# Second-half rework of the trunk: Strassen pair set, slot budget, wider weight splits, Vector-engine operand sums, accumulating residual writes

A Trainium2 kernel in Tile, reviewed for correctness before it was run.

## The reference

~~~python
import jax, jax.numpy as jnp
from jax import lax
import numpy as np
D_MODEL = 2048
BATCH = 1
SEQ = 256
DEPTH = 2
GRID_W = 64
MLA_HEADS = 8
Q_LORA = 512
KV_LORA = 512
QK_NOPE = 128
QK_ROPE = 64
V_HEAD = 128
ROPE_THETA = 10000.0
Q_BLOCK = 128
NA_HEADS = 8
NA_HEAD_DIM = 128
NA_KH = 8
NA_KW = 16
D_FF = 4 * D_MODEL
EPS = 1e-6
MLA_W = MLA_HEADS * V_HEAD
NA_W = NA_HEADS * NA_HEAD_DIM
IN_WIDTHS = (Q_LORA, KV_LORA, QK_ROPE, NA_W, NA_W, NA_W, D_MODEL, D_MODEL)
IN_SPLITS = tuple(int(v) for v in np.cumsum(IN_WIDTHS)[:-1])
IN_TOTAL = int(sum(IN_WIDTHS))
kernel_name = "hybrid_mla_natten_sqrelu_encoder"
def rmsnorm(x, g):
    xf = x.astype(jnp.float32)
    y = xf * lax.rsqrt(jnp.mean(xf * xf, axis=-1, keepdims=True) + EPS)
    return (y * g.astype(jnp.float32)).astype(x.dtype)
def rope(x, cos, sin):
    x1, x2 = jnp.split(x, 2, axis=-1)
    return jnp.concatenate([x1 * cos - x2 * sin, x2 * cos + x1 * sin], axis=-1)
def mla_attention(q_nope, q_pe, k_nope, k_pe, v):
    B, S, H, _ = q_nope.shape
    nblk = S // Q_BLOCK
    scale = (QK_NOPE + QK_ROPE) ** -0.5
    qn_b = q_nope.reshape(B, nblk, Q_BLOCK, H, QK_NOPE).transpose(1, 0, 2, 3, 4)
    qp_b = q_pe.reshape(B, nblk, Q_BLOCK, H, QK_ROPE).transpose(1, 0, 2, 3, 4)
    def block(args):
        qn, qp = args
        s = (jnp.einsum('bqhd,bkhd->bhqk', qn, k_nope)
             + jnp.einsum('bqhd,bkd->bhqk', qp, k_pe)).astype(jnp.float32) * scale
        p = jax.nn.softmax(s, axis=-1).astype(v.dtype)
        return jnp.einsum('bhqk,bkhd->bqhd', p, v)
    out = lax.map(block, (qn_b, qp_b))
    return out.transpose(1, 0, 2, 3, 4).reshape(B, S, H * V_HEAD)
def neighbourhood_attention(q, k, v, rpb):
    B, S, H, d = q.shape
    rows = S // GRID_W
    kh = min(NA_KH, rows)
    r = jnp.arange(rows)
    row_start = jnp.clip(r - kh // 2, 0, rows - kh)
    row_idx = row_start[:, None] + jnp.arange(kh)[None, :]
    c = jnp.arange(GRID_W)
    col_start = jnp.clip(c - NA_KW // 2, 0, GRID_W - NA_KW)
    col_ok = (c[None, :] >= col_start[:, None]) & (c[None, :] < col_start[:, None] + NA_KW)
    qg = q.reshape(B, rows, GRID_W, H, d)
    kg = k.reshape(B, rows, GRID_W, H, d)[:, row_idx]
    vg = v.reshape(B, rows, GRID_W, H, d)[:, row_idx]
    s = jnp.einsum('brqhd,brikhd->brhqik', qg, kg).astype(jnp.float32) * (d ** -0.5)
    dy = row_idx - r[:, None] + (NA_KH - 1)
    dx = jnp.clip(c[None, :] - c[:, None], -(NA_KW - 1), NA_KW - 1) + (NA_KW - 1)
    bias = rpb.astype(jnp.float32)[:, dy][..., dx]
    bias = bias.transpose(1, 0, 3, 2, 4)
    s = jnp.where(col_ok[:, None, :], s + bias[None], -jnp.inf)
    p = jax.nn.softmax(s.reshape(B, rows, H, GRID_W, kh * GRID_W), axis=-1)
    p = p.reshape(B, rows, H, GRID_W, kh, GRID_W).astype(v.dtype)
    out = jnp.einsum('brhqik,brikhd->brqhd', p, vg)
    return out.reshape(B, S, H * d)
def setup_inputs(seed: int = 0) -> dict:
    key = jax.random.key(seed)
    ks = jax.random.split(key, 16)
    f32 = jnp.float32
    def w(k, shape, fan_in):
        return jax.random.normal(k, shape, f32) * fan_in ** -0.5
    def gain(k, shape):
        return 1.0 + 0.01 * jax.random.normal(k, shape, f32)
    return {
        "x": jax.random.normal(ks[0], (BATCH, SEQ, D_MODEL), f32),
        "norm_mix": gain(ks[1], (DEPTH, D_MODEL)),
        "w_in": w(ks[2], (DEPTH, D_MODEL, IN_TOTAL), D_MODEL),
        "norm_qa": gain(ks[3], (DEPTH, Q_LORA)),
        "w_uq": w(ks[4], (DEPTH, Q_LORA, MLA_HEADS * (QK_NOPE + QK_ROPE)), Q_LORA),
        "norm_kva": gain(ks[5], (DEPTH, KV_LORA)),
        "w_ukv": w(ks[6], (DEPTH, KV_LORA, MLA_HEADS * (QK_NOPE + V_HEAD)), KV_LORA),
        "rpb": 0.02 * jax.random.normal(ks[7], (DEPTH, NA_HEADS, 2 * NA_KH - 1, 2 * NA_KW - 1), f32),
        "w_o_mla": w(ks[8], (DEPTH, MLA_W, D_MODEL), MLA_W),
        "w_o_na": w(ks[9], (DEPTH, NA_W, D_MODEL), NA_W),
        "w_out": w(ks[10], (DEPTH, D_MODEL, D_MODEL), D_MODEL),
        "norm_mlp": gain(ks[11], (DEPTH, D_MODEL)),
        "w_ff1": w(ks[12], (DEPTH, D_MODEL, D_FF), D_MODEL),
        "w_ff2": w(ks[13], (DEPTH, D_FF, D_MODEL), D_FF),
        "norm_final": gain(ks[14], (D_MODEL,)),
    }
def reference(x, norm_mix, w_in, norm_qa, w_uq, norm_kva, w_ukv, rpb, w_o_mla, w_o_na,
              w_out, norm_mlp, w_ff1, w_ff2, norm_final):
    B, S, _ = x.shape
    pos = jnp.arange(S, dtype=jnp.float32)
    inv_freq = 1.0 / (ROPE_THETA ** (jnp.arange(0, QK_ROPE, 2, dtype=jnp.float32) / QK_ROPE))
    ang = pos[:, None] * inv_freq[None, :]
    cos = jnp.cos(ang).astype(x.dtype)
    sin = jnp.sin(ang).astype(x.dtype)
    for l in range(DEPTH):
        u = rmsnorm(x, norm_mix[l])
        proj = u @ w_in[l]
        c_q, c_kv, k_pe, q_na, k_na, v_na, gate_a, gate_b = jnp.split(proj, IN_SPLITS, axis=-1)
        q = (rmsnorm(c_q, norm_qa[l]) @ w_uq[l]).reshape(B, S, MLA_HEADS, QK_NOPE + QK_ROPE)
        kv = (rmsnorm(c_kv, norm_kva[l]) @ w_ukv[l]).reshape(B, S, MLA_HEADS, QK_NOPE + V_HEAD)
        q_nope, q_pe = q[..., :QK_NOPE], q[..., QK_NOPE:]
        k_nope, v = kv[..., :QK_NOPE], kv[..., QK_NOPE:]
        q_pe = rope(q_pe, cos[:, None, :], sin[:, None, :])
        k_pe = rope(k_pe, cos, sin)
        y_a = mla_attention(q_nope, q_pe, k_nope, k_pe, v) @ w_o_mla[l]
        hs = (B, S, NA_HEADS, NA_HEAD_DIM)
        y_b = neighbourhood_attention(q_na.reshape(hs), k_na.reshape(hs), v_na.reshape(hs), rpb[l]) @ w_o_na[l]
        merged = jax.nn.sigmoid(gate_a) * y_a + jax.nn.sigmoid(gate_b) * y_b
        x = x + merged @ w_out[l]
        h = rmsnorm(x, norm_mlp[l]) @ w_ff1[l]
        x = x + jnp.square(jax.nn.relu(h)) @ w_ff2[l]
    return rmsnorm(x, norm_final)
_drawn_inputs = setup_inputs
def setup_inputs(seed=0):
    import zlib
    import numpy as np
    out = dict(_drawn_inputs(seed))
    spreads = {}
    factors = {'norm_mix': 8.0,
     'norm_qa': 8.0,
     'norm_kva': 8.0,
     'rpb': 8.0,
     'norm_mlp': 4.886,
     'norm_final': 5.589}
    for name, (base, spread) in spreads.items():
        noise = np.random.default_rng([zlib.crc32(name.encode()), seed]).standard_normal(out[name].shape)
        drawn = base * np.exp(spread * noise) if base else spread * noise
        out[name] = __import__('jax').numpy.asarray(drawn.astype(out[name].dtype))
    for name, factor in factors.items():
        out[name] = (out[name] * factor).astype(out[name].dtype)
    return out
~~~

## The kernel before

This version passed the check below.

~~~python
from contextlib import ExitStack
import concourse.bass as bass
import concourse.tile as tile
from concourse import mybir
from concourse.masks import make_identity
from concourse._compat import with_exitstack
F32 = mybir.dt.float32
F32R = mybir.dt.float32r
AF = mybir.ActivationFunctionType
ALU = mybir.AluOpType
AX = mybir.AxisListType
P = 128
S = 256
D = 2048
DEPTH = 2
LORA = 512
HEADS = 8
NOPE, ROPE, VD = 128, 64, 128
GRID_W = 64
NA_KH, NA_KW = 8, 16
EPS = 1e-6
NEG = -1.0e30
RPB_W = 2 * NA_KW - 1
NC = D // P
C_Q, C_KV, C_KPE, C_QN, C_KN, C_VN, C_GA, C_GB = 0, 512, 1024, 1088, 2112, 3136, 4160, 6208
MLA_SCALE = float((NOPE + ROPE) ** -0.5)
NA_SCALE = float(128 ** -0.5)
G_MIX, G_MLP, G_QA, G_KVA, G_ALL = 0, 2 * NC, 4 * NC, 4 * NC + 8, 4 * NC + 16
NSLOT, SMALL, RBUFS, HBUFS = 44, 8, 3, 4
SPAIRS = (0, 1, 3, 5, 7)
SPACING, LAG1, LAG2 = 6, 13, 3
@with_exitstack
def trunk(ctx: ExitStack, tc: tile.TileContext, x, w_in, w_uq, w_ukv, rpb, w_o_mla, w_o_na,
          w_out, w_ff1, w_ff2, gains, gain_fin, cos, sin, turns, halves, mask, out):
    nc = tc.nc
    const = ctx.enter_context(tc.tile_pool(name="const", bufs=1))
    slots = ctx.enter_context(tc.tile_pool(name="slots", bufs=NSLOT))
    keep = ctx.enter_context(tc.tile_pool(name="keep", bufs=2))
    psum = ctx.enter_context(tc.tile_pool(name="psum", bufs=8, space=bass.MemoryType.PSUM))
    tmp = wpool = None
    hbufs, smalls = HBUFS, SMALL
    def bank():
        return psum.tile([P, 512], F32, tag="bank", name="bank", bufs=8)
    abank = bank
    def pair():
        return slots.tile([P, 512], F32R, tag="slot", name="pair")
    def wide():
        return slots.tile([P, 512], F32, tag="slot", name="wide")
    def small():
        return tmp.tile([P, S], F32, tag="small", name="small", bufs=smalls)
    ident = const.tile([P, P], F32, name="ident")
    make_identity(nc, ident)
    ones = const.tile([P, P], F32, name="ones")
    nc.gpsimd.memset(ones, 1.0)
    mhalf = const.tile([P, 2], F32, name="mhalf")
    nc.gpsimd.memset(mhalf, -0.5)
    g_sb = const.tile([P, G_ALL], F32, name="g_sb")
    nc.scalar.dma_start(g_sb, gains)
    cos_sb = const.tile([P, S], F32, name="cos_sb")
    nc.gpsimd.dma_start(cos_sb, cos)
    sin_sb = const.tile([P, S], F32, name="sin_sb")
    nc.gpsimd.dma_start(sin_sb, sin)
    turn = const.tile([P, P], F32, name="turn")
    nc.gpsimd.dma_start(turn, turns)
    half = const.tile([P, 2], F32, name="half")
    nc.gpsimd.dma_start(half, halves)
    mask_sb = const.tile([P, GRID_W], F32, name="mask_sb")
    nc.gpsimd.dma_start(mask_sb, mask)
    xt = [const.tile([P, D], F32, name=f"xt{t}") for t in range(2)]
    pending, queued, clock = [], [], [0, -100]
    def tick():
        clock[0] += 1
        for i, (ready, gen) in enumerate(pending):
            if ready <= clock[0]:
                advance(i)
                return
        if queued and clock[0] - clock[1] >= SPACING:
            clock[1] = clock[0]
            pending.append((clock[0], queued.pop(0)))
            advance(len(pending) - 1)
    def advance(i):
        gen = pending[i][1]
        lag = next(gen, None)
        if lag is None:
            pending.pop(i)
        else:
            pending[i] = (clock[0] + lag, gen)
    def drain():
        while pending or queued:
            if pending:
                clock[0] = max(clock[0], pending[0][0])
            tick()
    def start(gen, lag):
        pending.append((clock[0] + lag, gen))
    def have(acts, k):
        while acts[k] is None:
            advance(min(range(len(pending)), key=lambda i: pending[i][0]))
        return acts[k]
    def split(dst, src, scale=1.0):
        nc.scalar.activation(dst[:, :S], src, AF.Copy, scale=scale)
        if isinstance(scale, float) and scale == 1.0:
            nc.vector.tensor_tensor(dst[:, S:], src, dst[:, :S].bitcast(F32), op=ALU.subtract)
        else:
            nc.vector.scalar_tensor_tensor(dst[:, S:], src, scale, dst[:, :S].bitcast(F32),
                                           op0=ALU.mult, op1=ALU.subtract)
    def weights(w, nk, c0, n, before=None):
        step = 2 if before else 4
        for k0 in range(0, nk, 2):
            if before:
                before(k0)
            if k0 % step == 0:
                raw = wpool.tile([P, 2048], F32, tag="raw", name="raw", bufs=RBUFS)
                raw = raw[:, :step * n].rearrange("p (k n) -> p k n", n=n)
                nc.sync.dma_start(raw, w[k0 * P:(k0 + step) * P, c0:c0 + n].rearrange("(k p) n -> p k n", p=P))
            hi = wpool.tile([P, 1024], F32R, tag="hi", name="hi", bufs=hbufs)
            lo = wpool.tile([P, 1024], F32R, tag="lo", name="lo", bufs=hbufs)
            hi, lo = (t[:, :2 * n].rearrange("p (k n) -> p k n", n=n) for t in (hi, lo))
            src = raw[:, k0 % step:k0 % step + 2]
            nc.scalar.copy(hi, src)
            nc.vector.tensor_tensor(lo, src, hi.bitcast(F32), op=ALU.subtract)
            yield k0, hi, lo
    def weights_twice(w, nk, c0, n):
        raw = wpool.tile([P, 2048], F32, tag="raw", name="raw", bufs=RBUFS)
        raw = raw[:, :nk * n].rearrange("p (k n) -> p k n", n=n)
        nc.sync.dma_start(raw, w[:nk * P, c0:c0 + n].rearrange("(k p) n -> p k n", p=P))
        for k0 in range(0, nk, 8):
            hi = wpool.tile([P, 1024], F32R, tag="hi", name="hi", bufs=hbufs)
            lo = wpool.tile([P, 1024], F32R, tag="lo", name="lo", bufs=hbufs)
            hi, lo = (t.rearrange("p (k e n) -> p k e n", e=2, n=n) for t in (hi, lo))
            src = raw[:, k0:k0 + 8]
            for e in range(2):
                nc.scalar.copy(hi[:, :, e], src)
                nc.vector.tensor_tensor(lo[:, :, e], src, hi[:, :, e].bitcast(F32), op=ALU.subtract)
            hi, lo = (t.rearrange("p k e n -> p k (e n)") for t in (hi, lo))
            yield k0, hi, lo
    def mm_b(ps, wh, wl, a, first, last):
        nc.tensor.matmul(ps, wh, a, start=first, stop=False)
        nc.tensor.matmul(ps[:, :S], wl, a[:, :S], start=False, stop=last)
    def mm_a(ps, a, t, wh, wl, first, last):
        nc.tensor.matmul(ps, a[:, t * P:(t + 1) * P], wh, start=first, stop=False)
        nc.tensor.matmul(ps, a[:, t * P:(t + 1) * P], wl, start=False, stop=False)
        nc.tensor.matmul(ps, a[:, S + t * P:S + (t + 1) * P], wh, start=False, stop=last)
    def mm_3(ps, ah, al, bh, bl, first, last):
        nc.tensor.matmul(ps, ah, bh, start=first, stop=False)
        nc.tensor.matmul(ps, ah, bl, start=False, stop=False)
        nc.tensor.matmul(ps, al, bh, start=False, stop=last)
    def whole(ps):
        h = small()
        nc.scalar.copy(h, ps[:, S:])
        t = small()
        nc.vector.tensor_tensor(t, ps[:, :S], h, op=ALU.add)
        return t
    def gemm_a(w, c0, acts, evac):
        nk = len(acts)
        ps = [bank() for _ in range(2)]
        for k0, wh, wl in weights(w, nk, c0, 512):
            for t in range(2):
                for k in range(k0, k0 + 2):
                    mm_a(ps[t], have(acts, k), t, wh[:, k - k0], wl[:, k - k0], k == 0, k == nk - 1)
                tick()
        for t in range(2):
            evac(t, ps[t])
    def gemm_b(w, c0, acts, evac, before=None, ahead=None):
        nk = len(acts)
        ps = [bank() for _ in range(4)]
        for k0, wh, wl in weights(w, nk, c0, 512, before):
            for m in range(4):
                ms = slice(m * P, (m + 1) * P)
                for k in range(2):
                    mm_b(ps[m], wh[:, k, ms], wl[:, k, ms], have(acts, k0 + k), k0 + k == 0, k0 + k == nk - 1)
                tick()
        if ahead:
            ahead()
        for m in range(4):
            evac(m, ps[m])
    def rows_of(col):
        dg = [keep.tile([P, P], F32, tag="diag", name="diag", bufs=4) for _ in range(2)]
        for t in range(2):
            nc.vector.tensor_scalar_mul(dg[t], ident, col[:, t:t + 1])
        yield 5
        pb = abank()
        for t in range(2):
            nc.tensor.matmul(pb[:, t * P:(t + 1) * P], ones, dg[t], start=True, stop=True)
        row = keep.tile([P, S], F32, tag="rrow", name="rrow", bufs=4)
        nc.vector.tensor_copy(row, pb[:, :S])
        return row
    def root(v, width, name):
        nc.vector.tensor_scalar(v, v, 1.0 / width, EPS, op0=ALU.mult, op1=ALU.add)
        col = keep.tile([P, 2], F32, tag="rcol", name=name, bufs=6)
        nc.gpsimd.tensor_tensor(col, v, mhalf, op=ALU.pow)
        return col
    class Norm:
        def __init__(self, width):
            self.width, self.acc = width, None
        def add(self, t):
            if self.acc is None:
                self.acc = tmp.tile([P, S], F32, tag="acc", name="acc", bufs=2)
                nc.scalar.activation(self.acc, t, AF.Square)
                return
            sq = small()
            nc.scalar.activation(sq, t, AF.Square)
            nc.gpsimd.tensor_tensor(self.acc, self.acc, sq, op=ALU.add)
        def scales(self):
            ps = abank()
            for t in range(2):
                nc.tensor.matmul(ps[:, 2 * t:2 * t + 2], self.acc[:, t * P:(t + 1) * P], ones[:, :2],
                                 start=True, stop=True)
            v = keep.tile([P, 2], F32, tag="var", name="var", bufs=2)
            nc.vector.tensor_copy(v, ps[:, 0:4:2])
            self.col = root(v, self.width, "col")
            self.row = yield from rows_of(self.col)
    class RowNorm:
        def __init__(self):
            self.sums = keep.tile([P, 2, 4], F32, tag="sums", name="sums", bufs=2)
        def add(self, t, c4):
            junk = keep.tile([P, 512], F32, tag="junk", name="junk", bufs=1)
            nc.scalar.activation(junk, xt[t][:, c4 * 512:(c4 + 1) * 512], AF.Square,
                                 accum_out=self.sums[:, t, c4:c4 + 1])
        def scale(self):
            v = keep.tile([P, 2], F32, tag="var", name="var", bufs=2)
            nc.vector.tensor_reduce(v, self.sums, axis=AX.X, op=ALU.add)
            self.col = root(v, D, "col")
        def scales(self):
            self.scale()
            self.half = keep.tile([P, 2], F32, tag="rcol", name="half", bufs=6)
            nc.vector.tensor_scalar_mul(self.half, self.col, 0.5)
            self.row = yield from rows_of(self.col)
    def operand(f, strassen):
        a11, a21, a12, a22, s1, s2, s3, s4 = (f[:, i] for i in range(8))
        if strassen:
            nc.gpsimd.tensor_tensor(s1, a21, a22, op=ALU.add)
            nc.gpsimd.tensor_tensor(s2, s1, a11, op=ALU.subtract)
            nc.gpsimd.tensor_tensor(s4, a12, s2, op=ALU.subtract)
            nc.gpsimd.tensor_tensor(s3, a21, a11, op=ALU.subtract)
        hi, lo = [], []
        for i in range(0, 8 if strassen else 4, 4):
            src = f[:, i:i + 4].rearrange("p a q -> p (a q)")
            h, lw = pair(), pair()
            nc.scalar.copy(h, src)
            nc.vector.tensor_tensor(lw, src, h.bitcast(F32), op=ALU.subtract)
            hi += [h[:, i * P:(i + 1) * P] for i in range(4)]
            lo += [lw[:, i * P:(i + 1) * P] for i in range(4)]
        return hi, lo
    def turned_pair(src, c, dst, j):
        tp = abank()
        for i in range(2):
            for t in range(2):
                nc.tensor.transpose(tp[:, (2 * i + t) * P:(2 * i + t + 1) * P],
                                    src(t)[:, (2 * c + i) * P:(2 * c + i + 1) * P], ident)
        f = tmp.tile([P, 8, P], F32, tag="f", name="f", bufs=2)
        nc.scalar.activation(f[:, :4].rearrange("p a q -> p (a q)"), tp, AF.Copy, scale=0.5)
        dst[j] = operand(f, j in SPAIRS)
        return
        yield
    def gemm_s(w, c0, acts, evac):
        n = len(acts)
        b = {}
        count = {}
        total = {i: 0 for i in range(1, 9)}
        for j in range(n):
            for i in (range(1, 8) if j in SPAIRS else (2, 3, 4, 4 + 4)):
                total[i] += 3 if j in SPAIRS else 6
        def mm3(i, ah, al, wh, wl):
            if i not in b:
                b[i], count[i] = bank(), 0
            for x, y in ((ah, wh), (ah, wl), (al, wh)):
                count[i] += 1
                nc.tensor.matmul(b[i], x, y, start=count[i] == 1, stop=count[i] == total[i])
        def half(src):
            hi = wpool.tile([P, 1024], F32R, tag="hi", name="hi", bufs=hbufs)[:, :src.shape[-1]]
            lo = wpool.tile([P, 1024], F32R, tag="lo", name="lo", bufs=hbufs)[:, :src.shape[-1]]
            nc.scalar.copy(hi, src)
            nc.vector.tensor_tensor(lo, src, hi.bitcast(F32), op=ALU.subtract)
            return [(hi[:, i:i + 512], lo[:, i:i + 512]) for i in range(0, src.shape[-1], 512)]
        for j in range(n):
            raw = wpool.tile([P, 2048], F32, tag="raw", name="raw", bufs=RBUFS)
            nc.sync.dma_start(raw.rearrange("p (k n) -> p k n", n=1024),
                              w[2 * j * P:(2 * j + 2) * P, c0:c0 + 1024].rearrange("(k p) n -> p k n", p=P))
            if j not in SPAIRS:
                for k in range(2):
                    left, right = half(raw[:, k * 1024:(k + 1) * 1024])
                    ah, al = have(acts, j)
                    for i, t, side in ((2, 0, right), (3, 0, left), (4, 1, right), (8, 1, left)):
                        mm3(i, ah[2 * k + t], al[2 * k + t], *side)
                        if t:
                            tick()
                continue
            b12, b11, b22, b21 = (raw[:, i:i + 512] for i in range(0, 2048, 512))
            t13 = wpool.tile([P, 1024], F32, tag="t", name="t13", bufs=4)
            nc.gpsimd.tensor_tensor(t13.rearrange("p (a n) -> p a n", a=2),
                                    b12.rearrange("p (a n) -> p a n", a=1).to_broadcast([P, 2, 512]),
                                    raw[:, 512:1536].rearrange("p (a n) -> p a n", a=2), op=ALU.subtract)
            t24 = wpool.tile([P, 1024], F32, tag="t", name="t24", bufs=4)
            nc.gpsimd.tensor_tensor(t24[:, :512], b22, t13[:, :512], op=ALU.subtract)
            nc.vector.tensor_tensor(t24[:, 512:], b21, t24[:, :512], op=ALU.subtract)
            w11, w22 = half(raw[:, 512:1536])
            w21, = half(b21)
            w1, w3 = half(t13)
            w2, w4 = half(t24)
            (a11, _, a12, a22, s1, s2, s3, s4), low = have(acts, j)
            (l11, _, l12, l22, r1, r2, r3, r4) = low
            mm3(1, a11, l11, *w11)
            mm3(2, a12, l12, *w21)
            tick()
            mm3(3, s4, r4, *w22)
            mm3(5, s1, r1, *w1)
            tick()
            mm3(7, s3, r3, *w3)
            mm3(6, s2, r2, *w2)
            tick()
            mm3(4, a22, l22, *w4)
        evac(b)
    def turned(src, c4, dst, scale):
        for c in range(0, 4, 2):
            tp = abank()
            for i in range(2):
                for t in range(2):
                    nc.tensor.transpose(tp[:, (2 * i + t) * P:(2 * i + t + 1) * P],
                                        src(t)[:, (c + i) * P:(c + i + 1) * P], ident)
            for i in range(2):
                a = pair()
                split(a, tp[:, i * S:(i + 1) * S], scale(4 * c4 + c + i))
                dst[4 * c4 + c + i] = a
            yield 1
    def turned_x(c4, dst, g0):
        return turned(lambda t: xt[t][:, c4 * 512:(c4 + 1) * 512], c4, dst, lambda c: g_sb[:, g0 + c:g0 + c + 1])
    def normed(norm, src, g):
        a = pair()
        split(a, src, g_sb[:, g:g + 1])
        norm.add(src)
        return a
    def rope(t, put):
        pr = abank()[:, :S]
        nc.tensor.matmul(pr, turn, t, start=True, stop=True)
        u = small()
        nc.vector.tensor_tensor(u, pr, sin_sb, op=ALU.mult)
        nc.vector.tensor_tensor(t, t, cos_sb, op=ALU.mult)
        nc.vector.tensor_tensor(t, t, u, op=ALU.add)
        put(t)
        return
        yield
    def softmax_pv(s, scale, vt, j, put):
        nmx = tmp.tile([P, 2], F32, tag="nmx", name="nmx", bufs=4)
        nc.vector.tensor_reduce(nmx, s, axis=AX.X, op=ALU.max, negate=True)
        if scale != 1.0:
            nms = tmp.tile([P, 2], F32, tag="nmx", name="nms", bufs=4)
            nc.vector.tensor_scalar_mul(nms, nmx, scale)
            nmx = nms
        p = tmp.tile([P, 2, S], F32, tag="sp", name="p", bufs=3)
        sm = tmp.tile([P, 2], F32, tag="sm", name="sm", bufs=4)
        for b in range(2):
            nc.scalar.activation(p[:, b], s[:, b], AF.Exp, bias=nmx[:, b:b + 1], scale=scale,
                                 accum_out=sm[:, b:b + 1])
        inv = tmp.tile([P, 2], F32, tag="inv", name="inv", bufs=4)
        nc.vector.reciprocal(inv, sm)
        for b in range(2):
            nc.vector.tensor_scalar_mul(p[:, b], p[:, b], inv[:, b:b + 1])
        yield LAG1
        pt = abank().rearrange("p (k q) -> p k q", k=2)
        for k in range(2):
            for b in range(2):
                nc.tensor.transpose(pt[:, k, b * P:(b + 1) * P], p[:, b, k * P:(k + 1) * P], ident)
        pp = tmp.tile([P, 2, 512], F32R, tag="pp", name="pp", bufs=2)
        nc.scalar.copy(pp[:, :, :S], pt)
        nc.vector.tensor_tensor(pp[:, :, S:], pt, pp[:, :, :S].bitcast(F32), op=ALU.subtract)
        yield LAG2
        po = abank()[:, :S]
        js = slice(j * P, (j + 1) * P)
        for k in range(2):
            mm_3(po, vt[k][0][:, js], vt[k][1][:, js], pp[:, k, :S], pp[:, k, S:], k == 0, k == 1)
        o = pair()
        split(o, po)
        put(o)
    def values(ps, col, t):
        vh = slots.tile([P, 512], F32R, tag="slot", name="vh")
        vl = slots.tile([P, 512], F32R, tag="slot", name="vl")
        nc.scalar.activation(vh, ps, AF.Copy, scale=col[:, t:t + 1])
        nc.vector.scalar_tensor_tensor(vl, ps, col[:, t:t + 1], vh.bitcast(F32),
                                       op0=ALU.mult, op1=ALU.subtract)
        return vh, vl
    def to_pair(norm, dst):
        def evac(m, ps):
            t = whole(ps)
            nc.vector.tensor_tensor(t, t, norm.row, op=ALU.mult)
            dst[m] = pair()
            split(dst[m], t)
        return evac
    def na_head(l, h, q, k, vt, put):
        mb = tmp.tile([P, 6, GRID_W], F32, tag="mb", name="mb", bufs=2)
        for e in range(2):
            src = rpb[l, h, 5 - e]
            nc.gpsimd.dma_start(
                mb[e * 64:(e + 1) * 64],
                bass.AP(tensor=src.tensor, offset=src.offset + 15,
                        ap=[[RPB_W - 1, GRID_W], [GRID_W * RPB_W, 6], [1, GRID_W]]))
        nc.gpsimd.tensor_tensor(mb, mb, mask_sb.rearrange("p (o k) -> p o k", o=1).to_broadcast(
            [P, 6, GRID_W]), op=ALU.add)
        ps_s = abank().rearrange("p (b k) -> p b k", b=2)
        for b in range(2):
            mm_3(ps_s[:, b], q[:, b * P:(b + 1) * P], q[:, S + b * P:S + (b + 1) * P],
                 k[:, :S], k[:, S:], True, True)
        s = tmp.tile([P, 2, S], F32, tag="sp", name="s", bufs=3)
        for b in range(2):
            nc.vector.scalar_tensor_tensor(
                s[:, b], ps_s[:, b], NA_SCALE, mb[:, 2 - 2 * b:6 - 2 * b].rearrange("p i k -> p (i k)"),
                op0=ALU.mult, op1=ALU.add)
        yield from softmax_pv(s, 1.0, vt, h % 4, put)
    def mla_head(h, qn, qr, kn, ke, vt, put):
        ps_s = abank().rearrange("p (b k) -> p b k", b=2)
        for b in range(2):
            bs, ls = slice(b * P, (b + 1) * P), slice(S + b * P, S + (b + 1) * P)
            mm_3(ps_s[:, b], qn[:, bs], qn[:, ls], kn[:, :S], kn[:, S:], True, False)
            mm_3(ps_s[:, b], qr[0][:, bs], qr[0][:, ls], ke[:, :S], ke[:, S:], False, True)
        yield from softmax_pv(ps_s, MLA_SCALE, vt, h % 2, put)
    def key_pe(ke):
        def put(t):
            for e in range(2):
                ke[e] = pair()
                split(ke[e], t, half[:, e:e + 1])
        return put
    def query_pe(qr):
        def put(t):
            qr[0] = pair()
            split(qr[0], t)
        return put
    def setter(dst, h):
        def put(o):
            dst[h] = o
        return put
    norm = RowNorm()
    xg = [None] * NC
    def load(c4):
        for t in range(2):
            queue = nc.sync if c4 == 0 else nc.scalar
            queue.dma_start(xt[t][:, c4 * 512:(c4 + 1) * 512], x[t * P:(t + 1) * P, c4 * 512:(c4 + 1) * 512])
    def enter(k0):
        if k0 == 0:
            load(0)
        if 2 <= k0 <= 6:
            load(k0 // 2)
        if k0 % 4 == 0:
            enter.gen = turned_x(k0 // 4, xg, G_MIX)
            for t in range(2):
                norm.add(t, k0 // 4)
        next(enter.gen)
    for l in range(DEPTH):
        half_a = ExitStack()
        hbufs, smalls = HBUFS, SMALL
        wpool = half_a.enter_context(tc.tile_pool(name="wpool", bufs=4, reuse_waits="tile"))
        tmp = half_a.enter_context(tc.tile_pool(name="tmp", bufs=2, reuse_waits="tile"))
        wi = w_in[l]
        mix = norm
        def scaled(mix=mix, first=l == 0):
            if first:
                start(mix.scales(), 0)
            if not hasattr(mix, "row"):
                drain()
        att_na, ke = [None] * HEADS, [None] * 2
        for g in range(2):
            qn, kn = [None] * 4, [None] * 4
            gemm_b(wi, C_QN + g * 512, xg, to_pair(mix, qn), enter if l == g == 0 else None,
                   scaled if g == 0 else None)
            gemm_b(wi, C_KN + g * 512, xg, to_pair(mix, kn))
            ps = [bank() for _ in range(2)]
            for k0, wh, wl in weights(wi, NC, C_VN + g * 512, 512):
                for t in range(2):
                    for k in range(k0, k0 + 2):
                        mm_a(ps[t], xg[k], t, wh[:, k - k0], wl[:, k - k0], k == 0, k == NC - 1)
                    tick()
                    tick()
            vt = [values(ps[t], mix.col, t) for t in range(2)]
            for j in range(4):
                h = g * 4 + j
                queued.append(na_head(l, h, qn[j], kn[j], vt, setter(att_na, h)))
        nq, nkv = Norm(LORA), Norm(LORA)
        cq, ckv = [None] * 4, [None] * 4
        def latent(dst, n, g0):
            def evac(m, ps):
                t = whole(ps)
                nc.vector.tensor_tensor(t, t, mix.row, op=ALU.mult)
                dst[m] = normed(n, t, g0 + m)
            return evac
        gemm_b(wi, C_Q, xg, latent(cq, nq, G_QA + 4 * l))
        start(nq.scales(), 10)
        gemm_b(wi, C_KV, xg, latent(ckv, nkv, G_KVA + 4 * l))
        start(nkv.scales(), 10)
        ps = bank()
        for k0, wh, wl in weights_twice(wi, NC, C_KPE, ROPE):
            for k in range(8):
                mm_b(ps, wh[:, k], wl[:, k], xg[k0 + k], k0 + k == 0, k0 + k == NC - 1)
        t = whole(ps)
        nc.vector.tensor_tensor(t, t, mix.row, op=ALU.mult)
        start(rope(t, key_pe(ke)), 4)
        part = {}
        def gate(th):
            def evac(t, ps):
                th[t] = tmp.tile([P, 512], F32, tag="th", name="th", bufs=4)
                nc.scalar.activation(th[t], ps, AF.Tanh, scale=mix.half[:, t:t + 1])
            return evac
        for c4 in range(4):
            th = [None] * 2
            def merge(t, ps):
                part[t, c4] = wide()
                nc.vector.scalar_tensor_tensor(part[t, c4], th[t], 1.0, ps, op0=ALU.add, op1=ALU.mult)
            gemm_a(wi, C_GB + c4 * 512, xg, gate(th))
            if c4 == 0:
                drain()
            gemm_a(w_o_na[l], c4 * 512, att_na, merge)
        att = [None] * HEADS
        for g in range(4):
            qn, kn, qr = [None] * 2, [None] * 2, [None]
            wk = [(wh[:, k], wl[:, k]) for _, wh, wl in weights(w_uq[l], 4, g * 384, 384) for k in range(2)]
            ps = bank()
            for k in range(4):
                mm_b(ps, wk[k][0][:, 2 * NOPE:], wk[k][1][:, 2 * NOPE:], cq[k], k == 0, k == 3)
            tick()
            t = whole(ps)
            nc.vector.tensor_tensor(t, t, nq.row, op=ALU.mult)
            start(rope(t, query_pe(qr)), 3)
            for m in range(2):
                ps = bank()
                ms = slice(m * NOPE, (m + 1) * NOPE)
                for k in range(4):
                    mm_b(ps, wk[k][0][:, ms], wk[k][1][:, ms], cq[k], k == 0, k == 3)
                    if k % 2:
                        tick()
                to_pair(nq, qn)(m, ps)
            wk = [(wh[:, k], wl[:, k]) for _, wh, wl in weights(w_ukv[l], 4, g * 512, 512) for k in range(2)]
            for m in range(2):
                ps = bank()
                ms = slice(m * 256, m * 256 + NOPE)
                for k in range(4):
                    mm_b(ps, wk[k][0][:, ms], wk[k][1][:, ms], ckv[k], k == 0, k == 3)
                    if k % 2:
                        tick()
                to_pair(nkv, kn)(m, ps)
            vv = lambda w: w.rearrange("p (h x) -> p h x", x=NOPE + VD)[:, :, NOPE:]
            vt = []
            for t in range(2):
                ps = bank()[:, :2 * VD]
                for k in range(4):
                    mm_a(ps, ckv[k], t, vv(wk[k][0]), vv(wk[k][1]), k == 0, k == 3)
                    if k % 2:
                        tick()
                v = pair()
                split(v, ps, nkv.col[:, t:t + 1])
                vt.append((v[:, :S], v[:, S:]))
            for j in range(2):
                h = g * 2 + j
                queued.append(mla_head(h, qn[j], qr, kn[j], ke[j], vt, setter(att, h)))
        mg = [None] * (NC // 2)
        for c4 in range(4):
            th = [None] * 2
            def merge(t, ps):
                m = part[t, c4]
                nc.vector.scalar_tensor_tensor(th[t], th[t], 1.0, ps, op0=ALU.add, op1=ALU.mult)
                nc.vector.tensor_tensor(m, m, th[t], op=ALU.add)
            gemm_a(wi, C_GA + c4 * 512, xg, gate(th))
            if c4 == 0:
                drain()
            gemm_a(w_o_mla[l], c4 * 512, att, merge)
        drain()
        half_a.close()
        last = l == DEPTH - 1
        half_b = ExitStack()
        hbufs, smalls = 5, 3
        wpool = half_b.enter_context(tc.tile_pool(name="wpool2", bufs=4, reuse_waits="tile"))
        tmp = half_b.enter_context(tc.tile_pool(name="tmp2", bufs=2, reuse_waits="tile"))
        for c4 in range(4):
            for c in range(2):
                start(turned_pair(lambda t, c4=c4: part[t, c4], c, mg, 2 * c4 + c), 0)
        def residual(g, n=None, then=None):
            def evac(b):
                x11, x12, x21, x22 = (xt[t][:, g * 1024 + 512 * side:g * 1024 + 512 * side + 512]
                                      for t, side in ((0, 1), (0, 0), (1, 1), (1, 0)))
                p1, u2, u3, u4 = (tmp.tile([P, 512], F32, tag="u", name="u", bufs=4) for _ in range(4))
                nc.scalar.copy(p1, b[1])
                nc.vector.tensor_tensor(x11, x11, b[2], op=ALU.add)
                nc.gpsimd.tensor_tensor(x11, x11, p1, op=ALU.add)
                nc.vector.tensor_tensor(x12, x12, b[3], op=ALU.add)
                nc.vector.tensor_tensor(x22, x22, b[8], op=ALU.add)
                nc.vector.tensor_tensor(x22, x22, b[5], op=ALU.add)
                nc.vector.tensor_tensor(u2, p1, b[6], op=ALU.add)
                nc.vector.tensor_tensor(u4, u2, b[5], op=ALU.add)
                nc.vector.tensor_tensor(u3, u2, b[7], op=ALU.add)
                nc.gpsimd.tensor_tensor(x12, x12, u4, op=ALU.add)
                nc.vector.tensor_tensor(x21, x21, b[4], op=ALU.add)
                nc.gpsimd.tensor_tensor(x22, x22, u3, op=ALU.add)
                nc.gpsimd.tensor_tensor(x21, x21, u3, op=ALU.add)
                for c4 in (2 * g, 2 * g + 1):
                    for t in range(2):
                        if n is not None:
                            n.add(t, c4)
                    if then is not None:
                        start(then(c4), 4)
            return evac
        mlp = RowNorm()
        xg = [None] * NC
        for g in range(2):
            gemm_s(w_out[l], g * 1024, mg,
                   residual(g, mlp, lambda c4, xg=xg: turned_x(c4, xg, G_MLP + l * NC)))
        def scaled_mlp():
            start(mlp.scales(), 0)
            while not hasattr(mlp, "row"):
                advance(len(pending) - 1)
        norm = RowNorm()
        nxt = [None] * NC
        NB = 4
        for b in range(NB):
            hid = [None] * (NC // 2)
            def relu2(m, ps, c4):
                if m % 2 == 0:
                    relu2.f = tmp.tile([P, 8, P], F32, tag="f", name="f", bufs=2)
                h = small()
                nc.scalar.copy(h, ps[:, S:])
                t = small()
                nc.vector.tensor_tensor(t, ps[:, :S], h, op=ALU.add)
                nc.vector.scalar_tensor_tensor(t, t, 0.0, mlp.row, op0=ALU.max, op1=ALU.mult)
                nc.scalar.activation(relu2.f[:, 2 * (m % 2):2 * (m % 2) + 2].rearrange("p a q -> p (a q)"), t, AF.Square)
                if m % 2:
                    j = 2 * c4 + m // 2
                    hid[j] = operand(relu2.f, j in SPAIRS)
            for c4 in range(4):
                gemm_b(w_ff1[l], b * D + c4 * 512, xg, lambda m, ps, c4=c4: relu2(m, ps, c4),
                       None, scaled_mlp if b == c4 == 0 else None)
            for g in range(2):
                if b < NB - 1:
                    ev = residual(g)
                elif last:
                    ev = residual(g, norm)
                else:
                    ev = residual(g, norm, lambda c4, nxt=nxt: turned_x(c4, nxt, G_MIX + (l + 1) * NC))
                gemm_s(w_ff2[l][b * D:(b + 1) * D, :], g * 1024, hid, ev)
            if last and b == NB - 2:
                gfin = [wide() for _ in range(4)]
                for c4 in range(4):
                    nc.gpsimd.dma_start(gfin[c4], gain_fin[:, c4 * 512:(c4 + 1) * 512].to_broadcast([P, 512]))
        xg = nxt
        if not last:
            start(norm.scales(), 10)
            while pending:
                drain()
        half_b.close()
    drain()
    norm.scale()
    for c4 in range(4):
        for t in range(2):
            cs = slice(c4 * 512, (c4 + 1) * 512)
            o = wide()
            nc.vector.scalar_tensor_tensor(o, xt[t][:, cs], norm.col[:, t:t + 1], gfin[c4],
                                           op0=ALU.mult, op1=ALU.mult)
            nc.sync.dma_start(out[t * P:(t + 1) * P, cs], o)
def _constants():
    import numpy as np
    inv = np.float32(1.0) / np.power(10000.0, np.arange(0, ROPE, 2) / ROPE).astype(np.float32)
    ang = (np.arange(S, dtype=np.float32)[:, None] * inv[None, :]).astype(np.float64)
    cos, sin = np.cos(ang).T, np.sin(ang).T
    cos = np.tile(cos, (4, 1)).astype(np.float32)
    sin = np.tile(np.concatenate([-sin, sin]), (2, 1)).astype(np.float32)
    p = np.arange(P)
    turns = (p[:, None] == (p ^ 32)[None, :]).astype(np.float32)
    halves = np.stack([p < 64, p >= 64], axis=1).astype(np.float32)
    c = np.arange(GRID_W)
    start = np.clip(c - NA_KW // 2, 0, GRID_W - NA_KW)[:, None]
    ok = (c[None, :] >= start) & (c[None, :] < start + NA_KW)
    mask = np.where(ok, 0.0, NEG).astype(np.float32)
    return {"cos": cos, "sin": sin, "turns": turns, "halves": halves, "mask": np.concatenate([mask, mask])}
def kernel(x, norm_mix, w_in, norm_qa, w_uq, norm_kva, w_ukv, rpb, w_o_mla, w_o_na, w_out,
           norm_mlp, w_ff1, w_ff2, norm_final):
    import numpy as np
    import concourse.bacc as bacc
    from concourse.bass_utils import run_bass_kernel_spmd
    cols = lambda a: np.asarray(a).reshape(-1, P).T
    gains = np.ascontiguousarray(np.concatenate(
        [cols(a) for a in (norm_mix, norm_mlp, norm_qa, norm_kva)], axis=1))
    rpb = np.asarray(rpb)
    rpb = np.broadcast_to(rpb[:, :, :, None, :], rpb.shape[:3] + (GRID_W, RPB_W))
    ins = {
        "x": np.ascontiguousarray(np.asarray(x).reshape(S, D)), "w_in": w_in, "w_uq": w_uq,
        "w_ukv": w_ukv, "rpb": rpb, "w_o_mla": w_o_mla, "w_o_na": w_o_na, "w_out": w_out,
        "w_ff1": w_ff1, "w_ff2": w_ff2, "gains": gains,
        "gain_fin": np.asarray(norm_final).reshape(1, D), **_constants(),
    }
    w_uq = np.asarray(w_uq).reshape(DEPTH, LORA, HEADS // 2, 2, NOPE + ROPE)
    ins["w_uq"] = np.concatenate([w_uq[..., :NOPE].reshape(DEPTH, LORA, HEADS // 2, 2 * NOPE),
                                  w_uq[..., NOPE:].reshape(DEPTH, LORA, HEADS // 2, 2 * ROPE)],
                                 axis=-1).reshape(DEPTH, LORA, HEADS * (NOPE + ROPE))
    nc = bacc.Bacc("TRN2", target_bir_lowering=False, num_devices=1, dynamic_dma_scratch_size=8192)
    arrays, args = {}, []
    for name, a in ins.items():
        a = np.ascontiguousarray(a)
        arrays[f"in_{name}"] = a
        args.append(nc.dram_tensor(f"in_{name}", a.shape, mybir.dt.from_np(a.dtype), kind="ExternalInput").ap())
    args.append(nc.dram_tensor("out_0", (S, D), F32, kind="ExternalOutput").ap())
    with tile.TileContext(nc, schedule_with_timeline_sim=True) as tc:
        trunk(tc, *args)
    r = run_bass_kernel_spmd(nc, [arrays], core_ids=[0])
    return np.asarray(r.results[0]["out_0"]).reshape(1, S, D)
~~~

## The change

The change takes elementwise work off GpSimd in the projection and MLP half. Strassen sums and norm accumulation move to the Vector engine, and most residual additions become accumulating DMAs issued from the GpSimd queue. Weight splits are widened to 2048 columns so that each hi/lo pair costs fewer instructions, with three buffers per tag. Three K pairs instead of five use the Strassen form, and the operand pool shrinks from 44 to 40 slots to pay for the wider weight tiles.

~~~diff
--- before.py
+++ after.py
@@ -25,10 +25,10 @@
 C_Q, C_KV, C_KPE, C_QN, C_KN, C_VN, C_GA, C_GB = 0, 512, 1024, 1088, 2112, 3136, 4160, 6208
 MLA_SCALE = float((NOPE + ROPE) ** -0.5)
 NA_SCALE = float(128 ** -0.5)
 G_MIX, G_MLP, G_QA, G_KVA, G_ALL = 0, 2 * NC, 4 * NC, 4 * NC + 8, 4 * NC + 16
-NSLOT, SMALL, RBUFS, HBUFS = 44, 8, 3, 4
-SPAIRS = (0, 1, 3, 5, 7)
+NSLOT, SMALL, RBUFS, HBUFS = 40, 8, 3, 4
+SPAIRS = (0, 3, 6)
 SPACING, LAG1, LAG2 = 6, 13, 3
 @with_exitstack
 def trunk(ctx: ExitStack, tc: tile.TileContext, x, w_in, w_uq, w_ukv, rpb, w_o_mla, w_o_na,
           w_out, w_ff1, w_ff2, gains, gain_fin, cos, sin, turns, halves, mask, out):
@@ -111,8 +111,17 @@
             if k0 % step == 0:
                 raw = wpool.tile([P, 2048], F32, tag="raw", name="raw", bufs=RBUFS)
                 raw = raw[:, :step * n].rearrange("p (k n) -> p k n", n=n)
                 nc.sync.dma_start(raw, w[k0 * P:(k0 + step) * P, c0:c0 + n].rearrange("(k p) n -> p k n", p=P))
+            if hbufs == 3:
+                if k0 % 4 == 0:
+                    his = wpool.tile([P, 2048], F32R, tag="hi", name="hi", bufs=hbufs)
+                    los = wpool.tile([P, 2048], F32R, tag="lo", name="lo", bufs=hbufs)
+                    his, los = (t[:, :4 * n].rearrange("p (k n) -> p k n", n=n) for t in (his, los))
+                    nc.scalar.copy(his, raw)
+                    nc.vector.tensor_tensor(los, raw, his.bitcast(F32), op=ALU.subtract)
+                yield k0, his[:, k0 % 4:k0 % 4 + 2], los[:, k0 % 4:k0 % 4 + 2]
+                continue
             hi = wpool.tile([P, 1024], F32R, tag="hi", name="hi", bufs=hbufs)
             lo = wpool.tile([P, 1024], F32R, tag="lo", name="lo", bufs=hbufs)
             hi, lo = (t[:, :2 * n].rearrange("p (k n) -> p k n", n=n) for t in (hi, lo))
             src = raw[:, k0 % step:k0 % step + 2]
@@ -198,9 +207,9 @@
                 nc.scalar.activation(self.acc, t, AF.Square)
                 return
             sq = small()
             nc.scalar.activation(sq, t, AF.Square)
-            nc.gpsimd.tensor_tensor(self.acc, self.acc, sq, op=ALU.add)
+            nc.vector.tensor_tensor(self.acc, self.acc, sq, op=ALU.add)
         def scales(self):
             ps = abank()
             for t in range(2):
                 nc.tensor.matmul(ps[:, 2 * t:2 * t + 2], self.acc[:, t * P:(t + 1) * P], ones[:, :2],
@@ -227,12 +236,12 @@
             self.row = yield from rows_of(self.col)
     def operand(f, strassen):
         a11, a21, a12, a22, s1, s2, s3, s4 = (f[:, i] for i in range(8))
         if strassen:
-            nc.gpsimd.tensor_tensor(s1, a21, a22, op=ALU.add)
-            nc.gpsimd.tensor_tensor(s2, s1, a11, op=ALU.subtract)
-            nc.gpsimd.tensor_tensor(s4, a12, s2, op=ALU.subtract)
-            nc.gpsimd.tensor_tensor(s3, a21, a11, op=ALU.subtract)
+            nc.vector.tensor_tensor(s1, a21, a22, op=ALU.add)
+            nc.vector.tensor_tensor(s2, s1, a11, op=ALU.subtract)
+            nc.vector.tensor_tensor(s4, a12, s2, op=ALU.subtract)
+            nc.vector.tensor_tensor(s3, a21, a11, op=ALU.subtract)
         hi, lo = [], []
         for i in range(0, 8 if strassen else 4, 4):
             src = f[:, i:i + 4].rearrange("p a q -> p (a q)")
             h, lw = pair(), pair()
@@ -265,39 +274,37 @@
                 b[i], count[i] = bank(), 0
             for x, y in ((ah, wh), (ah, wl), (al, wh)):
                 count[i] += 1
                 nc.tensor.matmul(b[i], x, y, start=count[i] == 1, stop=count[i] == total[i])
-        def half(src):
-            hi = wpool.tile([P, 1024], F32R, tag="hi", name="hi", bufs=hbufs)[:, :src.shape[-1]]
-            lo = wpool.tile([P, 1024], F32R, tag="lo", name="lo", bufs=hbufs)[:, :src.shape[-1]]
+        def parts(src):
+            hi = wpool.tile([P, 2048], F32R, tag="hi", name="hi", bufs=3)[:, :src.shape[-1]]
+            lo = wpool.tile([P, 2048], F32R, tag="lo", name="lo", bufs=3)[:, :src.shape[-1]]
             nc.scalar.copy(hi, src)
             nc.vector.tensor_tensor(lo, src, hi.bitcast(F32), op=ALU.subtract)
             return [(hi[:, i:i + 512], lo[:, i:i + 512]) for i in range(0, src.shape[-1], 512)]
         for j in range(n):
             raw = wpool.tile([P, 2048], F32, tag="raw", name="raw", bufs=RBUFS)
             nc.sync.dma_start(raw.rearrange("p (k n) -> p k n", n=1024),
                               w[2 * j * P:(2 * j + 2) * P, c0:c0 + 1024].rearrange("(k p) n -> p k n", p=P))
             if j not in SPAIRS:
+                ws = parts(raw)
                 for k in range(2):
-                    left, right = half(raw[:, k * 1024:(k + 1) * 1024])
+                    left, right = ws[2 * k:2 * k + 2]
                     ah, al = have(acts, j)
                     for i, t, side in ((2, 0, right), (3, 0, left), (4, 1, right), (8, 1, left)):
                         mm3(i, ah[2 * k + t], al[2 * k + t], *side)
                         if t:
                             tick()
                 continue
             b12, b11, b22, b21 = (raw[:, i:i + 512] for i in range(0, 2048, 512))
-            t13 = wpool.tile([P, 1024], F32, tag="t", name="t13", bufs=4)
-            nc.gpsimd.tensor_tensor(t13.rearrange("p (a n) -> p a n", a=2),
-                                    b12.rearrange("p (a n) -> p a n", a=1).to_broadcast([P, 2, 512]),
+            ts = wpool.tile([P, 4, 512], F32, tag="t", name="t", bufs=2)
+            t1, t3, t2, t4 = (ts[:, i] for i in range(4))
+            nc.vector.tensor_tensor(ts[:, :2], b12.rearrange("p (a n) -> p a n", a=1).to_broadcast([P, 2, 512]),
                                     raw[:, 512:1536].rearrange("p (a n) -> p a n", a=2), op=ALU.subtract)
-            t24 = wpool.tile([P, 1024], F32, tag="t", name="t24", bufs=4)
-            nc.gpsimd.tensor_tensor(t24[:, :512], b22, t13[:, :512], op=ALU.subtract)
-            nc.vector.tensor_tensor(t24[:, 512:], b21, t24[:, :512], op=ALU.subtract)
-            w11, w22 = half(raw[:, 512:1536])
-            w21, = half(b21)
-            w1, w3 = half(t13)
-            w2, w4 = half(t24)
+            nc.vector.tensor_tensor(t2, b22, t1, op=ALU.subtract)
+            nc.vector.tensor_tensor(t4, b21, t2, op=ALU.subtract)
+            w11, w22, w21 = parts(raw[:, 512:])
+            w1, w3, w2, w4 = parts(ts.rearrange("p a n -> p (a n)"))
             (a11, _, a12, a22, s1, s2, s3, s4), low = have(acts, j)
             (l11, _, l12, l22, r1, r2, r3, r4) = low
             mm3(1, a11, l11, *w11)
             mm3(2, a12, l12, *w21)
@@ -562,32 +569,37 @@
         drain()
         half_a.close()
         last = l == DEPTH - 1
         half_b = ExitStack()
-        hbufs, smalls = 5, 3
+        hbufs, smalls = 3, 3
         wpool = half_b.enter_context(tc.tile_pool(name="wpool2", bufs=4, reuse_waits="tile"))
         tmp = half_b.enter_context(tc.tile_pool(name="tmp2", bufs=2, reuse_waits="tile"))
         for c4 in range(4):
             for c in range(2):
                 start(turned_pair(lambda t, c4=c4: part[t, c4], c, mg, 2 * c4 + c), 0)
         def residual(g, n=None, then=None):
+            def put(x, u):
+                if n is None:
+                    nc.gpsimd.dma_start(x, u, accum_op=ALU.add)
+                else:
+                    nc.vector.tensor_tensor(x, x, u, op=ALU.add)
             def evac(b):
                 x11, x12, x21, x22 = (xt[t][:, g * 1024 + 512 * side:g * 1024 + 512 * side + 512]
                                       for t, side in ((0, 1), (0, 0), (1, 1), (1, 0)))
                 p1, u2, u3, u4 = (tmp.tile([P, 512], F32, tag="u", name="u", bufs=4) for _ in range(4))
                 nc.scalar.copy(p1, b[1])
                 nc.vector.tensor_tensor(x11, x11, b[2], op=ALU.add)
-                nc.gpsimd.tensor_tensor(x11, x11, p1, op=ALU.add)
+                put(x11, p1)
                 nc.vector.tensor_tensor(x12, x12, b[3], op=ALU.add)
                 nc.vector.tensor_tensor(x22, x22, b[8], op=ALU.add)
                 nc.vector.tensor_tensor(x22, x22, b[5], op=ALU.add)
                 nc.vector.tensor_tensor(u2, p1, b[6], op=ALU.add)
                 nc.vector.tensor_tensor(u4, u2, b[5], op=ALU.add)
                 nc.vector.tensor_tensor(u3, u2, b[7], op=ALU.add)
-                nc.gpsimd.tensor_tensor(x12, x12, u4, op=ALU.add)
+                put(x12, u4)
                 nc.vector.tensor_tensor(x21, x21, b[4], op=ALU.add)
-                nc.gpsimd.tensor_tensor(x22, x22, u3, op=ALU.add)
-                nc.gpsimd.tensor_tensor(x21, x21, u3, op=ALU.add)
+                put(x22, u3)
+                put(x21, u3)
                 for c4 in (2 * g, 2 * g + 1):
                     for t in range(2):
                         if n is not None:
                             n.add(t, c4)
~~~

## The check

The check is the build for the chip, then a run in the instruction-level simulator with its race detector on. The run must end, and the outputs must be finite and agree with the reference within bounds. The ways it can end:

A. it passes
B. a data race: two accesses to the same memory (SBUF, PSUM or DRAM) that nothing orders, a PSUM bank conflict among them
C. a semaphore race: a wait that different increments can meet, or an increment or clear that is not ordered with a wait and can change what the wait sees
D. deadlock or hang: instructions wait on each other for ever, whether the build finds the cycle, the simulator stops, or the run times out
E. NaN or inf turns up in an output or on the way
F. wrong values: finite, but they differ from the reference by more than the check allows
G. a read of memory that was never written or still holds another tile's data, or an access out of bounds
H. the build refuses the kernel: no space, an operand or instruction that the hardware rules do not allow, or a check of the builder such as low-precision accumulation
I. the chip stops the program with an error

## The review, before the run

**PSUM banks in `gemm_s` for `w_out`, g = 0 (least trusted).** The pool has eight banks under one tag. `gemm_s` holds b[1]..b[7] plus b[8] until `evac(b)`, after j = 7. Its operands `mg` come from eight `turned_pair` generators, each needing one more bank for `tp`. They are started with lag 0 and run one per `tick()`, after `have(acts, 0)` has run the first.

- Before, with SPAIRS (0, 1, 3, 5, 7): `have` gives 1, j = 0 gives 3 and j = 1 gives 3. At j = 2 the tick after i = 4 gives the eighth. Only then does i = 8 open b[8]. All eight transposes precede the eighth accumulator, with nothing to spare.
- After, with SPAIRS (0, 3, 6): `have` gives 1 and j = 0 gives 3, with seven accumulators open. At j = 1, which is now plain, the tick after i = 4 gives the fifth. Then `mm3(8, ...)` takes the eighth bank.
- The next tick emits the transposes for mg[5], which need a ninth bank. No accumulator is released before `evac`. That needs the j = 5 matmuls, which need mg[5].

Tiles of one tag are first written in code order, so this `tp` cannot go ahead of b[8]. The cycle is closed.

In g = 1, late `turned_x` transposes also follow b[8]. They feed only the later FF1, so they can wait for `evac`. The `ff2` calls receive complete `hid` lists.

**Slots in the MLA phase, NSLOT 40.** Live throughout are xg 16, cq 4, ckv 4, ke 2 and part 8, which is 34. Each head group adds qn 2, qr 1, kn 2 and vt 2. Group 0 already reaches 41 in code order, so progress depends on reordering later score matmuls.

At group 2's kn[0], even with every earlier head advanced as far as possible, vt1 (2), qn2[0], att[0], qr2 and qn2[1] remain. The total is 40, so kn[0] is the 41st. Freeing vt1 needs head 3's PV bank. That bank comes after head 4's score bank in code order, and head 4's scores need this kn[0]. The old 44 left room. This is a second, independent cycle.

**SBUF space.** In the second half, slots lose 4 × 2048 = 8192 bytes. hi/lo grow from 2·5·4096 to 2·3·8192, also 8192. `t` stays at 16384. The total is unchanged, about 220608 bytes per partition.

**Half-b slots.** hid is now 3·4 + 5·2 = 22, plus xg 16 = 38. With `gfin` the code-order peak still fits, because xg is finished before the last `relu2` evacuations.

**Wider `weights`.** `hbufs == 3` holds only in half b, where `before` is None. So step is 4, `raw` is [P, 4, 512], and the k0 % 4 slices match.

**Weight algebra.** `ts[:, :2]` is b12 − (b11, b22) = t1, t3, followed by t2 and t4. `parts(ts)` unpacks as w1, w3, w2, w4. `parts(raw[:, 512:])` gives b11, b22, b21. Correct.

**Matmul counts.** `total` follows SPAIRS: 3 per product per Strassen pair, 6 per plain pair. Start and stop agree for every bank.

**Accumulating DMA.** The Trainium skill's DMA page allows accumulation only from the GpSimd queue, which is used here, with matching fp32 dtypes. It also says nothing protects the destination bytes from another access in between. Tile tracks the writes to `xt` and the reads of `u`, so the next Vector addition waits. Destinations do not overlap within one DMA.

**Engine moves and numerics.** The Vector sums keep the same operands and all sit in SBUF from partition 0. Fewer Strassen pairs cannot worsen rounding. No new unwritten reads appear.

Chances: A 4%, B 1%, C 0.5%, D 91%, E 0.5%, F 1%, G 0.5%, H 1%, I 0.5%.
Forecast: D.

## The result

The version deadlocked.

~~~text
DeadlockException: Deadlock detected!
Tile pair_3547 (needed by I-3548, InstActivation from kernel.py::100) is waiting for a slot of tag 'slot' of pool 'slots' (bufs=40); all of that tag's slots are held by pair_112, pair_115, pair_147, pair_150, pair_1844, pair_1854, pair_186, pair_1865, pair_1876, pair_189, pair_2086, pair_2096, pair_2107, pair_2118, pair_221, pair_2218, pair_2221, pair_224, pair_258, pair_261, pair_291, pair_294, pair_328, pair_331, pair_3386, pair_3402, pair_3476, pair_3491, pair_3504, pair_3512, pair_361, pair_364, wide_2417, wide_2419, wide_2633, wide_2635, wide_2849, wide_2851, wide_3065, wide_3067.
Tile hi_3867 (needed by I-3869, InstTensorCopy from kernel.py::128) is waiting for a slot of tag 'hi' (without tag= or offset=, a tile's tag is its name) of pool 'wpool' (bufs=4); all of that tag's slots are held by hi_3636, hi_3640, hi_3746, hi_3750.
Tile raw_4053 (needed by I-4054, InstDMACopy from kernel.py::114) is waiting for a slot of tag 'raw' (without tag= or offset=, a tile's tag is its name) of pool 'wpool' (bufs=3); all of that tag's slots are held by raw_3865, raw_3942, raw_4009.
If the tiles on a line above must be live at the same time, raise bufs= for their tag or give some of them another tag.
  line 707, in kernel: with tile.TileContext(nc, schedule_with_timeline_sim=True) as tc:
~~~

## The repair

A later version passed the same check. Against the failing version:

~~~diff
--- before.py
+++ after.py
@@ -26,8 +26,8 @@
 MLA_SCALE = float((NOPE + ROPE) ** -0.5)
 NA_SCALE = float(128 ** -0.5)
 G_MIX, G_MLP, G_QA, G_KVA, G_ALL = 0, 2 * NC, 4 * NC, 4 * NC + 8, 4 * NC + 16
-NSLOT, SMALL, RBUFS, HBUFS = 40, 8, 3, 4
-SPAIRS = (0, 3, 6)
+NSLOT, SMALL, RBUFS, HBUFS = 44, 8, 3, 4
+SPAIRS = (2, 4, 6)
 SPACING, LAG1, LAG2 = 6, 13, 3
 @with_exitstack
 def trunk(ctx: ExitStack, tc: tile.TileContext, x, w_in, w_uq, w_ukv, rpb, w_o_mla, w_o_na,
@@ -295,6 +295,8 @@
                         if t:
                             tick()
                 continue
+            if j == SPAIRS[0]:
+                drain()
             b12, b11, b22, b21 = (raw[:, i:i + 512] for i in range(0, 2048, 512))
             ts = wpool.tile([P, 4, 512], F32, tag="t", name="t", bufs=2)
             t1, t3, t2, t4 = (ts[:, i] for i in range(4))
@@ -585,20 +587,20 @@
             def evac(b):
                 x11, x12, x21, x22 = (xt[t][:, g * 1024 + 512 * side:g * 1024 + 512 * side + 512]
                                       for t, side in ((0, 1), (0, 0), (1, 1), (1, 0)))
-                p1, u2, u3, u4 = (tmp.tile([P, 512], F32, tag="u", name="u", bufs=4) for _ in range(4))
+                p1, u2, u3, u4 = (wide() for _ in range(4))
                 nc.scalar.copy(p1, b[1])
+                nc.vector.tensor_tensor(u2, p1, b[6], op=ALU.add)
+                put(x11, p1)
+                nc.vector.tensor_tensor(u4, u2, b[5], op=ALU.add)
+                put(x12, u4)
+                nc.vector.tensor_tensor(u3, u2, b[7], op=ALU.add)
+                put(x21, u3)
+                put(x22, u3)
+                nc.vector.tensor_tensor(x22, x22, b[5], op=ALU.add)
+                nc.vector.tensor_tensor(x12, x12, b[3], op=ALU.add)
                 nc.vector.tensor_tensor(x11, x11, b[2], op=ALU.add)
-                put(x11, p1)
-                nc.vector.tensor_tensor(x12, x12, b[3], op=ALU.add)
                 nc.vector.tensor_tensor(x22, x22, b[8], op=ALU.add)
-                nc.vector.tensor_tensor(x22, x22, b[5], op=ALU.add)
-                nc.vector.tensor_tensor(u2, p1, b[6], op=ALU.add)
-                nc.vector.tensor_tensor(u4, u2, b[5], op=ALU.add)
-                nc.vector.tensor_tensor(u3, u2, b[7], op=ALU.add)
-                put(x12, u4)
                 nc.vector.tensor_tensor(x21, x21, b[4], op=ALU.add)
-                put(x22, u3)
-                put(x21, u3)
                 for c4 in (2 * g, 2 * g + 1):
                     for t in range(2):
                         if n is not None:
@@ -635,6 +637,10 @@
             for c4 in range(4):
                 gemm_b(w_ff1[l], b * D + c4 * 512, xg, lambda m, ps, c4=c4: relu2(m, ps, c4),
                        None, scaled_mlp if b == c4 == 0 else None)
+            if last and b == NB - 1:
+                gfin = [wide() for _ in range(4)]
+                for c4 in range(4):
+                    nc.gpsimd.dma_start(gfin[c4], gain_fin[:, c4 * 512:(c4 + 1) * 512].to_broadcast([P, 512]))
             for g in range(2):
                 if b < NB - 1:
                     ev = residual(g)
@@ -643,10 +649,6 @@
                 else:
                     ev = residual(g, norm, lambda c4, nxt=nxt: turned_x(c4, nxt, G_MIX + (l + 1) * NC))
                 gemm_s(w_ff2[l][b * D:(b + 1) * D, :], g * 1024, hid, ev)
-            if last and b == NB - 2:
-                gfin = [wide() for _ in range(4)]
-                for c4 in range(4):
-                    nc.gpsimd.dma_start(gfin[c4], gain_fin[:, c4 * 512:(c4 + 1) * 512].to_broadcast([P, 512]))
         xg = nxt
         if not last:
             start(norm.scales(), 10)
~~~

## Which parts matter

Each of these was run through the same check:

- the repair without its part at lines 298 to 298 (from `b12, b11, b22, b21 = (raw[:, i:i + 512] for i in range(0, 2048, 512))`) of the failing version: passed the check
- the repair without its part at lines 646 to 649 (from `if last and b == NB - 2:`) of the failing version: passed the check
- only the part of the repair at lines 29 to 30 (from `NSLOT, SMALL, RBUFS, HBUFS = 40, 8, 3, 4`) of the failing version: was refused by the build ("ValueError: Not enough space for pool "tmp2" with 19 kb per partition, max_allocated=0 in MemoryType.SB. There was 11.40625 kb per partition left /   Pool allocated at kernel.py:575 /   line 708, in kernel: trunk(tc, *args)")
- the repair without its part at lines 588 to 601 (from `p1, u2, u3, u4 = (tmp.tile([P, 512], F32, tag="u", name="u", bufs=4) f`) of the failing version: was refused by the build ("ValueError: Not enough space for pool "tmp2" with 19 kb per partition, max_allocated=0 in MemoryType.SB. There was 11.40625 kb per partition left /   Pool allocated at kernel.py:577 /   line 710, in kernel: trunk(tc, *args)")
- only the part of the repair at lines 298 to 298 (from `b12, b11, b22, b21 = (raw[:, i:i + 512] for i in range(0, 2048, 512))`) of the failing version: deadlocked, as before
- only the part of the repair at lines 588 to 601 (from `p1, u2, u3, u4 = (tmp.tile([P, 512], F32, tag="u", name="u", bufs=4) f`) of the failing version: deadlocked, as before

## Why

**Where it stopped.** The build stopped in the first half of layer 0, in the MLA head groups. The pools named are `slots` and `wpool`, not `wpool2`. Line 100 is the `nc.scalar.activation` in `split`.

**Which tiles.** Tiles and instructions share one running number, as `hi_3867` and its copy I-3869 show with `lo` between them. `wide_3065` and `wide_3067` are the last two `part` tiles, so group 0 begins at 3069.

- Numbers per piece: 58 for the `w_uq` half of a group, 76 for the `w_ukv` half, 9 for a rope, and 25, 8 and 10 for a head's three stages.
- Group 0 takes 58 + 9 + 76, so group 1 begins at 3212.
- Group 1 adds two score stages: 134 + 9 + 50, so group 2 begins at 3405. Group 1 ends with two value trips of 16 numbers, whose pairs are 3386 and 3402.
- In group 2 the `w_uq` half takes 58 + 9, plus 8 + 25 + 10 for heads 0 and 2, which reaches 3515. Then 10 for weights, 9 for a bank and its matmuls, 8 for head 1's transposes and 5 for evacuation reach 3547.

So `pair_3547` is group 2's `kn[0]`. The holders are 16 xg, 4 cq, 4 ckv, 2 ke, 8 part, vt of group 1 (3386, 3402), qn[0] (3476), att[0] (3491), qr (3504) and qn[1] (3512). That is 34 + 6 = 40.

**The cycle.** In code order:

1. group 1's values (holders)
2. `kn[0]` of group 2 (waiter)
3. head 4's score bank, on group 3's first tick (3634 + 19 = 3653)
4. head 3's PV bank, in group 3's value loop

The waiter needs a slot. The two value slots fall free only after head 3's PV. That PV's bank may not be written before head 4's score bank, and head 4's scores read `kn[0]`. Every other holder has a reader at or after head 4's scores. The cause is `NSLOT, SMALL, RBUFS, HBUFS = 40, 8, 3, 4`. The `hi` and `raw` lines of the message are the gate GEMM queued behind this.

**The repair.** By this reading, raising NSLOT to 44 is the cure; the version before the change passed with that count.

Alone it did not fit. Four slots cost 8 KiB, and `tmp2` wanted 19 kb with 11.40625 left. In lines 588 to 601, `(wide() for _ in range(4))` takes the four 2 KiB `u` tiles out of `tmp2`, leaving 11 kb by arithmetic. Without that part the build refuses the kernel. That part alone, with 40 slots, still deadlocks. Both are therefore needed, the slot count by the reading above; the two without the other parts were not run.

The `drain()` at line 298 and the removal of the old `gfin` block at 646 to 649 are each not needed while the other stays: the repair passed with each left out in turn. Leaving out both was not run, nor was leaving out the new `gfin` block under `if last and b == NB - 1:`. `drain()` alone deadlocked.

**Not settled.** `SPAIRS = (2, 4, 6)` stands in the same part as NSLOT, so no run separates them. By reading, (0, 3, 6) contains a second cycle over PSUM banks in the first `gemm_s`. There the eighth accumulator comes before the transposes of `mg[5]`, and no bank is free until `evac`. With (2, 4, 6), `have` gives one transpose and j = 0 and 1 give eight ticks. All eight transposes then precede the last four accumulators. The failing build gave out earlier and says nothing of this; 44 slots with (0, 3, 6) and `u` in slots is not run.

The reordered additions in `evac` were tested only together with `wide()`. Counts between 40 and 44 are not run.

## On a chip

Nothing reaches a chip: `DeadlockException` is raised at the `with tile.TileContext(...)` line, before any program is run. The objection is real, because the code order admits no placement in 40 slots; this rests on the tool message and the code.

## The review in hindsight

The forecast letter was right, and one of its two causes is the one the tool reports. The deciding step is "At group 2's kn[0], even with every earlier head advanced as far as possible, vt1 (2), qn2[0], att[0], qr2 and qn2[1] remain. The total is 40, so kn[0] is the 41st." The holder list matches that inventory tile for tile, and the named chain through head 4's scores closes the cycle.

What is missing is the order in which the build meets the two. The review gave the PSUM banks of `gemm_s` as the least trusted place and called the slot count "a second, independent cycle". The slot shortage lies in the first half of layer 0, which the code writes before any `gemm_s`, so the build meets it first. Placing the two in code order would have shown which one the message would name.

The PSUM argument still holds by reading, but no run above reached it. The estimate "The total is unchanged, about 220608 bytes per partition" was right that the two 8192-byte moves cancel. The build's refusal of 44 slots alone agrees that there was no room for 8 KiB more.

## What to carry to other kernels

When a change lowers `bufs` of a shared tag to pay for space in one phase, recount the live tiles in every other phase that uses the tag. Count at the worst code position, and follow what must run before each holder is released. That path may pass through a second tag's order: here a slot depended on a PSUM bank whose predecessor in code order needed the waiting tile. Restoring the count may need space freed elsewhere, as the refused build shows.
